# A change to a kernel

A Trainium2 kernel in raw Bass. Each change is traced through the code before it is run; then its result is given, and at the end why.

## The inputs

From the reference program:

~~~python
D_MODEL = 1024
BATCH = 1
SEQ = 256
DEPTH = 2
DEC_BATCH = 8
DEC_SEQ = 4
PAST_LEN = 2048
PAGE_SIZE = 128
N_A_LAYERS = (DEPTH + 1) // 2
N_B_LAYERS = DEPTH // 2
N_VRES = max(N_B_LAYERS - 1, 0)
CHUNK = 128
A_WIDTH = 2 * D_MODEL
A_GROUPS = 8
A_GROUP_DIM = A_WIDTH // A_GROUPS
HEAD_DIM = 64
N_HEADS = D_MODEL // HEAD_DIM
LORA_W = 64
LORA_A = 64
LORA_V = 32
LORA_G = 160
D_FF = 2816
N_EXPERTS = 8
TOP_K = 2
RMS_EPS = 1e-6
LN_EPS = 1e-5
GN_EPS = 64e-5
kernel_name = "gmlp_chunk_rwkv7_hybrid_step"
~~~

The reference program's inputs, by name, type and shape:

~~~text
x_prompt: float32 [1, 256, 1024]
x_sample: float32 [8, 4, 1024]
state_shift: float32 [1, 8, 1024]
state_wkv: float32 [1, 8, 16, 64, 64]
norm_mix_g: float32 [2, 1024]
norm_ffn_g: float32 [2, 1024]
norm_out_g: float32 [1024]
a_w_in: float32 [1, 1024, 4096]
a_b_in: float32 [1, 4096]
a_ln_g: float32 [1, 2048]
a_ln_b: float32 [1, 2048]
a_w_s: float32 [1, 8, 128, 128]
a_b_s: float32 [1, 8, 128]
a_w_out: float32 [1, 2048, 1024]
b_mu: float32 [1, 6, 1024]
b_w_rkv: float32 [1, 3, 1024, 1024]
b_w0: float32 [1, 1024]
b_w1: float32 [1, 1024, 64]
b_w2: float32 [1, 64, 1024]
b_a0: float32 [1, 1024]
b_a1: float32 [1, 1024, 64]
b_a2: float32 [1, 64, 1024]
b_v0: float32 [0, 1024]
b_v1: float32 [0, 1024, 32]
b_v2: float32 [0, 32, 1024]
b_g1: float32 [1, 1024, 160]
b_g2: float32 [1, 160, 1024]
b_k_k: float32 [1, 1024]
b_k_a: float32 [1, 1024]
b_r_k: float32 [1, 16, 64]
b_lnx_g: float32 [1, 1024]
b_lnx_b: float32 [1, 1024]
b_w_out: float32 [1, 1024, 1024]
f_w_gate: float32 [1, 1024, 2816]
f_w_up: float32 [1, 1024, 2816]
f_w_down: float32 [1, 2816, 1024]
m_router: float32 [1, 1024, 8]
m_w_gate: float32 [1, 8, 1024, 2816]
m_w_up: float32 [1, 8, 1024, 2816]
m_w_down: float32 [1, 8, 2816, 1024]
~~~

## The kernel

This version passes the check below. Parts that the changes do not touch are left out, as marked.

~~~python
from contextlib import ExitStack
import concourse.bass as bass
from concourse import mybir
ALU = mybir.AluOpType
ACT = mybir.ActivationFunctionType
AX_X = mybir.AxisListType.X
F32 = mybir.dt.float32
F32R = mybir.dt.float32r
I32 = mybir.dt.int32
U32 = mybir.dt.uint32
P = 128
D, DC = 1024, 8
NP_, NB, NS = 256, 8, 4
SMP = NB * NS
T = NP_ + SMP
TILES = ((0, 128), (128, 128), (256, 32))
AW, AC = 2048, 16
G = 8
FF, FC = 2816, 22
H, HD = 16, 64
LW, LG = 64, 160
E_, CAP = 8, 96
# ... lines 23 to 34 left out
def trunk_kernel(nc, a, out):
    with ExitStack() as ctx:
# ... lines 37 to 40 left out
        banks = [ctx.enter_context(nc.psum_tensor(f"bank{i}", [P, 512], F32)) for i in range(8)]
# ... lines 42 to 45 left out
        ident = sb("ident", [P, P])
# ... lines 47 to 107 left out
        hH, hL = [sb(name, [P, FC, CAP], F32R) for name in ("hH", "hL")]
        with nc.sbuf_tensor("ytk", [P, 3, 2, D], F32) as ytk:
# ... lines 110 to 112 left out
        xgH, xgL = [sb(name, [P, DC, 2 * CAP], F32R) for name in ("xgH", "xgL")]
# ... lines 114 to 116 left out
        yS = sb("yS", [P, D])
# ... lines 118 to 120 left out
        Sx = sb("Sx", [P, 3, 2 * CAP])
        Sx0 = sb("Sx0", [P, 3, CAP], F32R)
        Dh = nc.dram_tensor("token_rows", (T, D), F32, kind="Internal").ap()
        Dy = nc.dram_tensor("expert_rows", (E_ * CAP + 1, D), F32, kind="Internal").ap()
        def view(off, n, pattern=None, parts=P, mem=None, **kw):
            v = (arena if mem is None else mem)[0:parts, off:off + n]
            return v.rearrange(pattern, **kw) if pattern else v
        def tokens(off, chunks=DC):
            return view(off, chunks * T, "p (c t) -> p c t", c=chunks)
        def slot(i, pattern, parts=P, n=SLOT, off=0, **kw):
            return view(i * SLOT + off, n, pattern, parts=parts, **kw)
        B = [RING * SLOT + DC * T * k for k in range(10)]
        TOK = B[9] + DC * T
        CHN = TOK + 9 * D
# ... lines 135 to 154 left out
        wsT = view(CHN, G * P, "p (g t) -> p g t", g=G)
        wsraw = view(CHN + G * P, G * P, "p (g t) -> p g t", g=G)
        wsS = view(CHN + 2 * G * P, G * SMP, "p (g t) -> p g t", g=G)
        lnst = view(CHN + 2 * G * P + G * SMP, 3 * 4 * 6, "p (i q s) -> p i q s", i=3, q=4)
        lnmv = view(CHN + 2 * G * P + G * SMP + 72, 6, "p (i s) -> p i s", i=3)
        lnrs = view(CHN + 2 * G * P + G * SMP + 78, 6, "p (i s) -> p i s", i=3)
        xstat = view(CHN + 2 * G * P + G * SMP + 84, 9, "p (k i) -> p k i", k=3)
# ... lines 162 to 175 left out
        ysq = view(CHN + 1024, 4 * T, "p (c t) -> p c t", c=4)
# ... lines 177 to 185 left out
        St = view(CHN, 2 * 512, "p (b c i) -> p b c i", b=2, c=DC)
        W1 = view(CHN + 1024, D, "p (x c i) -> p x c i", x=2, c=DC)
        Us = view(CHN + 2048, D, "p (x c i) -> p x c i", x=2, c=DC)
        mskW = view(CHN + 3072, 512, "p (m t) -> p m t", m=4)
        lvlW = view(CHN + 3584, 6 * 256, "p (l x t) -> p l x t", l=6, x=2)
        msk = view(CHN + 5120, 256, "p (m t) -> p m t", m=4)
        lvl = view(CHN + 5376, 768, "p (l x t) -> p l x t", l=6, x=2)
        lw1 = view(CHN + 3072, T, parts=LW)
        la1 = view(CHN + 3072 + T, T)[LW:P]
        lg1 = view(CHN + 6144, 2 * T, "p (k t) -> p k t", k=2)
        segm = view(CHN + 6144 + 2 * T, T)
        pc = view(CHN + 7008, 96, "p (c s) -> p c s", c=DC)
        pcn = view(CHN + 7104, 96, "p (c s) -> p c s", c=DC)
        id64 = view(CHN + 7200, 64)
        mskS = view(CHN + 7424, 2 * SMP, "p (r t) -> p r t", parts=2 * SMP, r=2)
        bmask = view(CHN + 7552, NB, parts=2 * SMP)
        router = view(CHN + 7560, 64, "p (k e) -> p k e", k=DC)
        lastc = view(CHN, 72, "p (c n) -> p c n", c=DC)
        shrow = view(CHN + 128, D, parts=1 + NB)
        nat = [view(o, 512, "p (q h j) -> p q h j", q=NB // 2, h=2) for o in
               (B[9], B[9] + 512, B[9] + 1024, B[9] + 1536, CHN + 7680, CHN + 8192, B[0] + 5888, B[0] + 6400)]
        S0 = [view(o + 512 * q, 512, "p (b i) -> p b i", b=NB) for o in (B[6], B[0] + 2304) for q in range(4)]
        KBx = view(B[8], 2048, "p (k x b j) -> p k x b j", parts=2 * SMP, k=2, x=2, b=NB)
        MSq = view(CHN + 3072, D, "p (h r t) -> p h r t", parts=2 * SMP, h=H, r=2)
        W1q = view(CHN + 4096, 512, parts=2 * SMP)
        Qs = view(CHN + 4608, 256, "p (q r t) -> p q r t", q=4, r=2)
        XTq, Xq, T1q = [view(B[0] + 4352 + 512 * k, 512, "p (h t) -> p h t", parts=2 * SMP, h=H) for k in range(3)]
        SB = slice(SMP, 2 * SMP)
        wkvo = view(CHN + 1024 + 4 * T, 512, "p (c j) -> p c j", c=DC)
        def eview(off, n, pattern=None, parts=P, **kw):
            return view(off, n, pattern, parts=parts, mem=emem, **kw)
        tri = eview(0, P)
        slots_i = eview(128, CAP)
        exp_i = eview(224, E_)
        rbase = 256
        def rt3(k, dt=F32):
            v_ = eview(rbase + 32 * k, 27, "p (i e) -> p i e", i=3)
            return v_ if dt is F32 else v_.bitcast(dt)
        top, topi, topf = rt3(1), rt3(2, U32), rt3(3)
        oh1, oh2, chosen, place, wts = rt3(4), rt3(5), rt3(6), rt3(7), rt3(8)
        most = eview(rbase + 300, 2)
        most_i = eview(rbase + 302, 1).bitcast(I32)
        tokid = eview(rbase + 304, 3)
        pk = eview(rbase + 308, 6, "p (i k) -> p i k", i=3)
        pk1, pk2, pk3 = [eview(rbase + 316 + 8 * k, 6, "p (i k) -> p i k", i=3) for k in range(3)]
        ci = eview(rbase + 340, 6, "p (i k) -> p i k", i=3).bitcast(I32)
        ixi = eview(rbase + 348, E_).bitcast(I32)
        ost = eview(rbase + 356, 9, "p (k i) -> p k i", k=3)
        w7 = eview(rbase + 476, 9, "p (k i) -> p k i", k=3)
        ost2 = eview(rbase + 486, 3)
        lnT, rinvT, slot_w = eview(760, 3), eview(764, 3), eview(768, 1, parts=CAP)
        sq3 = tokens(36096)
# ... lines 238 to 244 stand in the diff
        tsel = eview(rbase + 416, 48, "p (i k e) -> p i k e", i=3, k=2)
        S = {}
        for name in """const pool_order vec_in x_in wsS_in vec_ready tr_ready xt_ready sq_ready
            norm_sum rms_ready rinv_ready h_ready f_hi f_lo f_xh f_xl bias_lo sq_sum gr_ready ws_tr ws_copied ws_masked z_ready gelu_done
            v_tr v_evac v_aggr std_ready v_rstd v_norm mix_ready mix_done ao_ready ffg_ready ffu_ready
# ... lines 250 to 254 left out
            gn_root gn_add g_ready yg_ready wo_ready r_const edge_rows r_logit r_chain r_exp r_sel r_pos r_most x0_rows x0_high
            h_tr h_act h_dve e_sx e_ix e_it e_rows e_xtr e_xga e_xgd e_piece e_hi e_lo e_sg e_he e_htr e_hh e_hl e_ya e_yd
            e_yout hrow_out c_chain c_idx c_in c_add o_next o_std chunkv_out y_out q_pe q_act q_dve q_pool exp_ready scaled r_done rows_in
            vec2_in x_sq x_scaled last_sx""".split():
# ... lines 259 to 280 left out
        for c in range(DC):
            for hf in range(2):
                piece([(lambda s: fring[:, s, 0:11 * P].rearrange("p (k n) -> p k n", k=11),
                        w_d[:, 11 * hf:11 * hf + 11, P * c:P * c + P])], "f_lo", W_LO + 22 + 2 * c + hf + 1)
# ... lines 285 to 289 left out
        piece([(lambda s: slot(s, None, parts=LW, n=D), a["b_w2"][0]),
# ... lines 291 to 296 left out
        piece([(lambda s: slot(s, None, n=D), a["b_g2"][0, 0:P]),
               (lambda s: slot(s, None, parts=LG - P, n=D, off=D), a["b_g2"][0, P:LG])], "g_ready", DC)
# ... lines 299 to 329 left out
        def norm_root(k):
            nc.scalar.wait_ge(S["norm_sum"], k)
            nc.scalar.activation(rt[:, :], banks[6][:, 0:T], ACT.Sqrt, bias=eps[:, 0:1],
                                 scale=1.0 / D).then_inc(S["rms_ready"], 1)
        def norm_act(k, sq):
# ... lines 335 to 337 left out
            nc.scalar.activation(rt[:, :], banks[6][:, 0:T], ACT.Ln, bias=eps[:, 0:1],
                                 scale=1.0 / D).then_inc(S["rms_ready"], 1)
            nc.scalar.wait_ge(S["rms_ready"], k)
            nc.scalar.activation(rinv[:, :], rt[:, :], ACT.Exp, scale=-0.5).then_inc(S["rinv_ready"], 1)
# ... lines 342 to 459 left out
        def _(sp):
# ... lines 461 to 512 left out
            def y_store(rd, e):
                sp.wait_ge(S["e_ya"], rd * E_ + (e + 1))
                sp.wait_ge(S["e_yd"], rd * E_ + (e + 1))
                sp.dma_start(Dy[CAP * e:CAP * e + CAP, :], yS[0:CAP, :]).then_inc(S["e_yout"], 16)
# ... lines 517 to 527 left out
            def rows_store():
                for i, (t0, n) in enumerate(TILES):
                    sp.wait_ge(S["h_act"], 7 + i)
                    sp.dma_start(Dh[t0:t0 + n, :], hrow[i][0:n, :]).then_inc(S["hrow_out"], 16)
# ... lines 532 to 555 left out
        def _(pool):
# ... lines 557 to 669 left out
            g.memset(chosen, 0.0).then_inc(S["r_const"], 1)
            g.memset(place, 0.0).then_inc(S["r_const"], 1)
# ... lines 672 to 683 left out
            for e in (LAST, E_):
                pool.dma_start(Dy[CAP * e:CAP * e + 1, :], yS[0:1, :]).then_inc(S["edge_rows"], 16)
# ... lines 686 to 696 left out
            g.tensor_tensor(wL[:, hslot(1), :], ering[:, eslot(1), :], wH[:, hslot(1), :].bitcast(F32),
                            ALU.subtract).then_inc(S["e_lo"], 1)
# ... lines 699 to 704 left out
            def e_round(rd):
# ... lines 706 to 715 left out
                if rd:
                    pool.wait_ge(S["e_yout"], rd * 16 * E_ + 16 * LAST)
                    pool.wait_ge(S["e_piece"], rd * ALL + ALL)
                else:
                    pool.wait_ge(S["e_yout"], 16 * LAST)
# ... lines 721 to 739 left out
        def _(act):
# ... lines 741 to 743 left out
            for i, (_, n) in enumerate(TILES):
# ... lines 745 to 750 left out
                nc.scalar.activation(xstat[0:n, 1, i:i + 1], xstat[0:n, 0, i:i + 1], ACT.Sqrt, bias=eps[0:n, 0:1],
                                     scale=1.0 / D).then_inc(S["std_ready"], 1)
# ... lines 753 to 845 left out
            for hf in range(2):
                act.wait_ge(S["end_tr"], hf + 1)
# ... lines 848 to 898 left out
            s_.activation(kkT, kkT, ACT.Exp, scale=-0.5).then_inc(S["kn_root"], 1)
            act.wait_ge(S["scan_ready"], DC + 1)
            s_.activation(dT, dT, ACT.Exp, scale=-DECAY).then_inc(S["exp_ready"], 1)
            act.wait_ge(S["kk_chain"], DC + 2)
            s_.activation(kkT, t1T, ACT.Exp, scale=-DECAY).then_inc(S["exp_ready"], 1)
            act.wait_ge(S["exp_ready"], 2)
            s_.activation(t1T, t1T, ACT.Exp, scale=DECAY).then_inc(S["exp_ready"], 1)
# ... lines 906 to 911 left out
            for st in steps:
# ... lines 913 to 982 left out
                elif k == "gv":
                    c = st[1]
                    act.wait_ge(S["gn_var"], c + 1)
                    s_.activation(rstd[:, c, :], banks[4 + c % 2][:, 0:T], ACT.Ln, bias=eps[:, 2:3], scale=1.0 / HD) \
# ... lines 987 to 990 left out
                elif k == "gx":
                    act.wait_ge(S["gn_root"], DC)
                    for c in range(DC):
                        s_.activation(rstd[:, c, :], rstd[:, c, :], ACT.Exp, scale=-0.5).then_inc(S["gn_root"], 1)
# ... lines 995 to 1001 left out
            def e_x_high(rd, e):
                for j in range(2):
                    act.wait_ge(S["e_xtr"], rd * 2 * E_ + (2 * e + j + 1))
                    s_.activation(xgH[:, 4 * j:4 * j + 4, CAP * (e % 2):CAP * (e % 2) + CAP],
                                  banks[2 + j][:, 0:4 * CAP].rearrange("p (c s) -> p c s", c=4),
                                  ACT.Copy).then_inc(S["e_xga"], 1)
            def e_result(rd, e):
# ... lines 1009 to 1013 left out
                s_.activation(yS[0:CAP, 0:512], banks[4][0:CAP, :], ACT.Copy).then_inc(S["e_ya"], 1)
# ... lines 1015 to 1046 left out
            for rows, lo, hi in ((P, 0, 2), (SMP, 2, 3)):
                s_.activation(lnT[0:rows, lo:hi], banks[2][0:rows, lo:hi], ACT.Ln, bias=eps[0:rows, 0:1],
                              scale=1.0 / D).then_inc(S["rms_ready"], 1)
            act.wait_ge(S["rms_ready"], 4)
            for rows, lo, hi in ((P, 0, 2), (SMP, 2, 3)):
                s_.activation(rinvT[0:rows, lo:hi], lnT[0:rows, lo:hi], ACT.Exp, scale=-0.5).then_inc(S["rinv_ready"], 1)
# ... lines 1053 to 1055 left out
            for i, (_, n) in enumerate(TILES):
                s_.activation(wts[0:n, i, 1:2], wts[0:n, i, 0:1], ACT.Exp, scale=rinvT[0:n, i:i + 1]).then_inc(S["r_exp"], 1)
# ... lines 1058 to 1061 left out
            def e_round(rd):
# ... lines 1063 to 1066 left out
                for g in range(ALL):
# ... lines 1068 to 1070 left out
                    if i in SILU_AT:
# ... lines 1072 to 1076 left out
                        if main(rd) and e == 0:
                            act.wait_ge(S["r_exp"], 4)
                            s_.activation(sgE[:, 0:w], banks[0][0:CAP, 0:w], ACT.Silu, scale=slot_w).then_inc(S["e_sg"], 1)
                        else:
                            s_.activation(sgE[:, 0:w], banks[0][0:CAP, 0:w], ACT.Silu).then_inc(S["e_sg"], 1)
                    if i in HID_AT:
# ... lines 1083 to 1085 left out
                        s_.activation(hH[:, 4 * q:4 * q + nb, :], banks[6 + q % 2][:, 0:nb * CAP]
# ... lines 1087 to 1089 left out
                    if main(rd) and g in (4, 5, 6):
                        n = TILES[g - 4][1]
                        act.wait_ge(S["h_dve"], g - 3)
                        s_.activation(hrow[g - 4][0:n, :], hrow[g - 4][0:n, :], ACT.Copy, scale=rinvT[0:n, g - 4:g - 3]) \
                            .then_inc(S["h_act"], 1)
# ... lines 1095 to 1100 stand in the diff
                    if g + 2 < ALL and not (main(rd) and g == 0):
                        e_w_high(rd, g + 2)
# ... lines 1103 to 1113 stand in the diff
                    act.wait_ge(S["c_add"], ps * 6 + 12)
                    e_round(ps + 1)
                act.wait_ge(S["c_add"], 24)
                for i, (_, n) in enumerate(TILES):
                    s_.activation(ytk[0:n, i, 1, :], xtk[0:n, i, :], ACT.Square, accum_out=ost[0:n, 0, i:i + 1]) \
                        .then_inc(S["o_std"], 1)
                    act.wait_ge(S["o_std"], 2 * i + 1)
# ... lines 1121 to 1128 stand in the diff
                    s_.activation(ytk[0:n, i, 1, 0:512], xtk[0:n, i, 0:512], ACT.Square, accum_out=ost[0:n, 0, i:i + 1]) \
# ... lines 1130 to 1136 stand in the diff
                        .then_inc(S["o_std"], 1)
                    act.wait_ge(S["o_std"], 3 + 2 * i + 1)
                    act.wait_ge(S["o_next"], 11 + i + 1)
                    s_.activation(ost[0:n, 1, i:i + 1], ost2[0:n, i:i + 1], ACT.Sqrt, bias=ost[0:n, 0, i:i + 1], scale=1.0 / D) \
                        .then_inc(S["o_std"], 1)
                for i in (1, 2):
# ... lines 1143 to 1145 left out
                    s_.activation(ytk[0:n, i, 0, 0:512], ytk[0:n, i, 0, 0:512], ACT.Copy, scale=ost[0:n, 2, i:i + 1]) \
                        .then_inc(S["h_act"], 1)
        @block.vector
        def _(dve):
# ... lines 1150 to 1172 left out
            def a_w_low(n):
# ... lines 1174 to 1176 left out
                v.tensor_tensor(low, raw, inW[n % 3].bitcast(F32), ALU.subtract).then_inc(S["f_lo"], 1)
            def o_w_low(c):
# ... lines 1179 to 1181 left out
                v.tensor_tensor(low, raw, outW[c % 3].bitcast(F32), ALU.subtract).then_inc(S["f_lo"], 1)
# ... lines 1183 to 1188 left out
            def v_scale(i):
                n = TILES[i][1]
                dve.wait_ge(S["rows_in"], 64)
                v.scalar_tensor_tensor(out=vtok[0:n, i, :], in0=vtok[0:n, i, :], scalar=lnmv[0:n, i, 0:1],
                                       in1=lnG[0:n, :], op0=ALU.subtract, op1=ALU.mult).then_inc(S["v_rstd"], 1)
# ... lines 1194 to 1201 left out
            for c in range(DC):
                dve.wait_ge(S["h_ready"], c + 1)
                v.scalar_tensor_tensor(out=inL[:, c, :], in0=banks[c][:, 0:T], scalar=vcol("norm_mix_g", c), in1=inH[:, c, :].bitcast(F32),
                                       op0=ALU.mult, op1=ALU.subtract).then_inc(S["f_xl"], 1)
            for n in range(1, 32):
                a_w_low(n)
                if n == 21:
                    for hf in range(2):
                        dve.wait_ge(S["ws_tr"], hf + 1)
                        v.tensor_copy(wsT[:, 4 * hf:4 * hf + 4, :], banks[4 + hf][:, :].rearrange("p (g t) -> p g t", g=4)) \
# ... lines 1212 to 1242 left out
            v.tensor_tensor(bsL[:, :, :], bsB, bsH[:, :, :].bitcast(F32), ALU.subtract).then_inc(S["bias_lo"], 1)
            o_w_low(0)
            dve.wait_ge(S["gelu_done"], 32)
            for c in range(AC + 1):
# ... lines 1247 to 1251 left out
                if c:
                    dve.wait_ge(S["f_xh"], c)
                    v.tensor_tensor(vL[:, c - 1, :], vP[:, c - 1, :], vH[:, c - 1, :].bitcast(F32), ALU.subtract).then_inc(S["f_xl"], 1)
            def f_w_low(n):
                dve.wait_ge(S["f_hi"], W_LO + n + 1)
                w = f_words(n)
                v.tensor_tensor(fw[n % FRING][1][:, 0:w], fring[:, (F_GU + n) % RING, 0:w],
                                fw[n % FRING][0][:, 0:w].bitcast(F32), ALU.subtract).then_inc(S["f_lo"], 1)
            def f_x_low(c):
                dve.wait_ge(S["f_xh"], X_HI + c + 1)
                v.scalar_tensor_tensor(out=fxL[:, c, :], in0=xT[:, c, :], scalar=vcol("norm_ffn_g", c),
                                       in1=fxH[:, c, :].bitcast(F32), op0=ALU.mult, op1=ALU.subtract).then_inc(S["f_xl"], 1)
# ... lines 1264 to 1314 left out
            v.tensor_tensor(xxT[:, :, 1:NP_], hT[:, :, 0:NP_ - 1], hT[:, :, 1:NP_], ALU.subtract).then_inc(S["xx_ready"], 1)
# ... lines 1316 to 1319 left out
            v.tensor_tensor(xs[:, :, :, 0], shift, hs[:, :, :, 0], ALU.subtract).then_inc(S["xx_ready"], 1)
# ... lines 1321 to 1325 left out
            def kv_w_low(j):
                dve.wait_ge(S["f_hi"], KV_HI + j + 1)
                v.tensor_tensor(lowW[(KV + j) % RING][:, :], slot((KV + j) % RING, None), kvW[j % 3][:, :].bitcast(F32),
                                ALU.subtract).then_inc(S["f_lo"], 1)
# ... lines 1330 to 1365 left out
            v.tensor_tensor(dT, t1T, dT, ALU.subtract).then_inc(S["scan_ready"], 1)
# ... lines 1367 to 1498 left out
            def e_w_low(rd, g):
                dve.wait_ge(S["e_hi"], rd * ALL + (g + 1))
                v.tensor_tensor(wL[:, hslot(g), :], ering[:, eslot(g), :], wH[:, hslot(g), :].bitcast(F32),
                                ALU.subtract).then_inc(S["e_lo"], 1)
            def row_low(n):
# ... lines 1504 to 1506 left out
                v.tensor_tensor(dst[:, 512 * q:512 * q + 512], banks[ROWS_AT[n]][0:TILES[i][1], :],
                                src[:, 512 * q:512 * q + 512].bitcast(F32), ALU.subtract).then_inc(S["f_xl"], 1)
# ... lines 1509 to 1537 left out
            for k, dst in ((0, oh1), (1, oh2)):
                step(v.tensor_tensor(dst[:, :, 0:8], bc(exp_i, 1, [P, 3, E_]), topf[:, :, k:k + 1].to_broadcast([P, 3, E_]),
                                     ALU.is_equal))
            steps_done()
            v.tensor_tensor(chosen[:, :, 0:8], oh1[:, :, 0:8], oh2[:, :, 0:8], ALU.add).then_inc(S["r_sel"], 1)
            v.tensor_tensor(wts[:, :, 0:1], top[:, :, 1:2], top[:, :, 0:1], ALU.subtract).then_inc(S["r_sel"], 1)
# ... lines 1544 to 1546 left out
            link(v.tensor_copy(place[:, :, 0:8], banks[4][:, 32:56].rearrange("p (i e) -> p i e", i=3)))
            for i, (_, n) in enumerate(TILES):
                v.tensor_scalar(Sx0[0:n, i, :], slots_i[0:n, :], place[0:n, i, 0:1], chosen[0:n, i, 0:1],
                                ALU.is_equal, ALU.mult).then_inc(S["e_sx"], 1)
            row_low(5)
            def choice_tokens(i):
                n = TILES[i][1]
                for k in range(2):
                    v.scalar_tensor_tensor(out=tsel[0:n, i, k, :], in0=exp_i[0:n, :], scalar=topf[0:n, i, k:k + 1],
                                           in1=tokid[0:n, i:i + 1].to_broadcast([n, E_]), op0=ALU.is_equal,
                                           op1=ALU.mult).then_inc(S["e_sx"], 1)
            def choice_place(i):
                n = TILES[i][1]
                for k in range(2):
                    step(v.scalar_tensor_tensor(out=psel[0:n, i, k, :], in0=exp_i[0:n, :], scalar=topf[0:n, i, k:k + 1],
                                                in1=place[0:n, i, 0:8], op0=ALU.is_equal, op1=ALU.mult,
                                                accum_out=pk[0:n, i, k:k + 1]))
                choice_tokens(i)
            def choice_slots(tiles):
                steps_done()
                for i in tiles:
                    n = TILES[i][1]
                    for k in range(2):
                        v.tensor_scalar(Sx[0:n, i, CAP * k:CAP * k + CAP], slots_i[0:n, :], pk[0:n, i, k:k + 1], None,
                                        ALU.is_equal).then_inc(S["e_sx"], 1)
# ... lines 1572 to 1574 left out
            def e_x_low(rd, e):
                for j in range(2):
                    dve.wait_ge(S["e_xga"], rd * 2 * E_ + (2 * e + j + 1))
                    o = CAP * (e % 2)
                    v.tensor_tensor(xgL[:, 4 * j:4 * j + 4, o:o + CAP],
                                    banks[2 + j][:, 0:4 * CAP].rearrange("p (c s) -> p c s", c=4),
                                    xgH[:, 4 * j:4 * j + 4, o:o + CAP].bitcast(F32), ALU.subtract).then_inc(S["e_xgd"], 1)
            def e_result(rd, e):
# ... lines 1583 to 1587 left out
                v.tensor_copy(yS[0:CAP, 512:1024], banks[5][0:CAP, :]).then_inc(S["e_yd"], 1)
            def c_index(rd):
                base = 0 if main(rd) else rd * 4 + 1
                trash = (LAST if main(rd) else E_) * CAP
# ... lines 1592 to 1598 left out
                if main(rd):
                    v.scalar_tensor_tensor(out=pk2, in0=topf[:, :, 0:2], scalar=float(LAST), in1=pk2, op0=ALU.is_lt,
# ... lines 1601 to 1606 left out
            def last_slots():
                for i, (_, n) in enumerate(TILES):
                    for k in range(2):
                        v.scalar_tensor_tensor(out=w7[0:n, k, i:i + 1], in0=topf[0:n, i, k:k + 1], scalar=float(LAST),
                                               in1=wts[0:n, i, 3 + k:4 + k], op0=ALU.is_equal, op1=ALU.mult) \
                            .then_inc(S["o_next"], 1)
                dve.wait_ge(S["o_next"], 6)
                for i, (_, n) in enumerate(TILES):
# ... lines 1615 to 1622 stand in the diff
                dve.wait_ge(S["c_in"], 16 * (j + 1))
                if k:
# ... lines 1625 to 1636 stand in the diff
                n = TILES[i][1]
                dve.wait_ge(S["c_add"], 6 + i + 1)
                v.tensor_tensor(ytk[0:n, i, 0, 0:512], xtk[0:n, i, 0:512], outg[0:n, 0:512], ALU.mult) \
                    .then_inc(S["o_next"], 1)
            def combine(rd):
# ... lines 1642 to 1658 left out
            for hf in range(2):
                dve.wait_ge(S["x0_rows"], hf + 1)
                v.tensor_tensor(hS[:, hf, :], banks[6 + hf][0:CAP, :],
                                gainB[0:CAP, 512 * hf:512 * hf + 512], ALU.mult).then_inc(S["x0_high"], 1)
# ... lines 1663 to 1665 left out
            def e_round(rd):
# ... lines 1667 to 1673 left out
                for g in range(ALL):
# ... lines 1675 to 1706 left out
                    if i in HID_AT:
# ... lines 1708 to 1710 left out
                        v.tensor_tensor(hL[:, 4 * q:4 * q + nb, :], banks[6 + q % 2][:, 0:nb * CAP]
                                        .rearrange("p (j s) -> p j s", j=nb), hH[:, 4 * q:4 * q + nb, :].bitcast(F32),
                                        ALU.subtract).then_inc(S["e_hl"], 1)
                    if main(rd) and e == LAST:
# ... lines 1715 to 1728 left out
            with dve.If(dve.value_load(most_i[0:1, 0:1], min_val=0, max_val=T) > CAP):
                add_last(0)
                add_last(1)
                with dve.Fori(0, 2) as ps:
                    dve.wait_ge(S["c_add"], ps * 6 + 12)
                    dve.wait_ge(S["c_in"], ps * 96 + 96)
                    v.tensor_scalar(place, place, float(-CAP), None, ALU.add).then_inc(S["o_next"], 1)
                    v.tensor_scalar(pk, pk, float(-CAP), None, ALU.add).then_inc(S["o_next"], 1)
# ... lines 1737 to 1740 left out
                    v.reciprocal(ost[0:n, 2, i:i + 1], ost[0:n, 1, i:i + 1]).then_inc(S["r_chain"], 1)
                    dve.wait_ge(S["r_chain"], r_first + i + 1)
                    v.scalar_tensor_tensor(out=ytk[0:n, i, 0, :], in0=xtk[0:n, i, :], scalar=ost[0:n, 2, i:i + 1],
                                           in1=outg[0:n, :], op0=ALU.mult, op1=ALU.mult).then_inc(S["h_dve"], 1)
            with dve.Else():
# ... lines 1746 to 1751 stand in the diff
                        .then_inc(S["o_next"], 1)
                    add_half(1, i)
                for i, (_, n) in enumerate(TILES):
                    dve.wait_ge(S["o_std"], 3 + 2 * i + 2)
                    link(v.reciprocal(ost[0:n, 2, i:i + 1], ost[0:n, 1, i:i + 1]))
# ... lines 1757 to 1761 left out
        def _(pe):
# ... lines 1763 to 1765 left out
            t.transpose(banks[7][:, 0:P], vecrows[:, 0, :], ident[:, :]).then_inc(S["tr_ready"], 1)
            for i, (t0, n) in enumerate(TILES):
                pe.wait_ge(S["x_scaled"], 2 * i + 2)
                for c in range(DC):
                    if i == 0 and c == 7:
                        pe.wait_ge(S["vec_ready"], 1)
                    mm = t.transpose(banks[c][:, t0:t0 + n], xnrow[0:n, i, P * c:P * c + P], ident[0:n, 0:n])
# ... lines 1773 to 1780 left out
            def v_transposes(q):
# ... lines 1782 to 1784 left out
                for i, (t0, n) in enumerate(TILES):
                    for j in range(4):
                        mm = t.transpose(banks[(4, 5, 7)[i]][0:n, P * j:P * j + P], vT[:, 4 * q + j, t0:t0 + n],
                                         ident[:, :])
# ... lines 1789 to 1793 left out
            for n in range(16):
# ... lines 1795 to 1807 left out
                if n == 9:
                    pe.wait_ge(S["v_evac"], 12)
                    pe.wait_ge(S["vec2_in"], 16 * 8)
                    for g_ in range(G):
                        mm = t.transpose(banks[4 + g_ // 4][:, P * (g_ % 4):P * (g_ % 4) + P], wsraw[:, g_, :], ident[:, :])
# ... lines 1813 to 1815 left out
                    t.transpose(banks[7][:, 0:VEC_N - P], vecrows[0:VEC_N - P, 1, :], ident[0:VEC_N - P, 0:VEC_N - P]) \
# ... lines 1817 to 1819 left out
                if 11 <= n < 15:
# ... lines 1821 to 1823 left out
                    for c in (2 * n - 22, 2 * n - 21):
                        if c >= 2:
                            pe.wait_ge(S["xt_ready"], c - 1)
                        for i, (t0, rows) in enumerate(TILES):
                            mm = t.transpose(banks[4 + c % 2][:, t0:t0 + rows], xtok[0:rows, i, P * c:P * c + P],
                                             ident[0:rows, 0:rows])
# ... lines 1830 to 1834 left out
            for c in range(AC):
# ... lines 1836 to 1839 left out
                t.matmul(banks[c % 4][:, 0:T], onesR[:, :], bsH[:, c // 2, :], start=True, stop=False, skip_group_check=True)
                t.matmul(banks[c % 4][:, 0:T], onesR[:, :], bsL[:, c // 2, :], start=False, stop=False, skip_group_check=True)
                for i, (t0, n) in enumerate(TILES):
                    w = wsT[:, c // 2, :] if i < 2 else wsS[0:SMP, c // 2, :]
                    mm = t.matmul(banks[c % 4][:, t0:t0 + n], vtok[0:n, i, P * c:P * c + P], w,
                                  start=False, stop=True, skip_group_check=True)
# ... lines 1846 to 1877 left out
            for n in range(22, FPIECES):
                c, hf = (n - 22) // 2, n % 2
# ... lines 1880 to 1888 left out
                for k in range(11):
                    if c == 0:
                        pe.wait_ge(S["f_xl"], X_LO + DC + 11 * hf + k + 1)
# ... lines 1892 to 1942 left out
            def to_tokens(m):
# ... lines 1944 to 1949 left out
                for n in range(6 * m, 6 * m + 6):
# ... lines 1951 to 1953 left out
                    t0, rows = TILES[i]
# ... lines 1955 to 2020 left out
            for st in steps:
                k = st[0]
                if k == "score":
# ... lines 2024 to 2031 left out
                    for p in (2 * g_, 2 * g_ + 1):
                        for m, src in enumerate((kT, aT)):
                            for h2, ch in ((0, 0), (1, 1), (0, 1), (1, 0)):
                                o, t0 = 256 * (p % 2), 128 * i + 64 * ch
# ... lines 2036 to 2325 left out
            def row_logits(c):
                pe.wait_ge(S["xt_ready"], 3 * DC + c + 1)
                for i, (t0, n) in enumerate(TILES):
                    mm = t.matmul(banks[4][0:n, 8 * i:8 * i + 8], xT[:, c, t0:t0 + n], router[:, c, :],
                                  start=(c == 0 and i == 0), stop=(c == DC - 1), skip_group_check=True)
                return mm
            def row_transposes(n):
                i, q = n % 3, n // 3
                t0, rows = TILES[i]
                pe.wait_ge(S["xt_ready"], 3 * DC + 4 * q + 4)
                for j in range(4):
                    mm = t.transpose(banks[ROWS_AT[n]][0:rows, P * j:P * j + P], xT[:, 4 * q + j, t0:t0 + rows], ident[:, :])
# ... lines 2338 to 2358 left out
            for i, (_, n) in enumerate(TILES):
                for j in range(i + 1):
                    nj = TILES[j][1]
                    lhs = tri[0:n, 0:n] if j == i else ones[0:nj, 0:n]
                    mm = t.matmul(banks[4][0:n, 32 + 8 * i:40 + 8 * i], lhs, chosen[0:nj, j, 0:8],
                                  start=first, stop=(j == i), skip_group_check=True)
# ... lines 2365 to 2368 left out
            for c in (0, DC - 1):
                for i, (t0, n) in enumerate(TILES):
                    mm = t.matmul(banks[2][0:n, i:i + 1], sq3[:, c, t0:t0 + n], ones[:, 0:1],
                                  start=(c == 0 and i == 0), stop=(c > 0), skip_group_check=True)
            mm.then_inc(S["norm_sum"], 1)
            def e_index(rd):
                pe.wait_ge(S["e_sx"], rd * 6 + 15)
                for i, (_, rows) in enumerate(TILES):
                    for k in range(2):
                        mm = t.matmul(banks[3][0:CAP, 500:500 + E_], Sx[0:rows, i, CAP * k:CAP * k + CAP], tsel[0:rows, i, k, :],
# ... lines 2379 to 2382 left out
            for hf in range(2):
                for i, (_, n) in enumerate(TILES):
                    if hf == 0:
                        pe.wait_ge(S["e_sx"], i + 1)
                    for name, base, src in (("f_xh", ROW_XH, (xrH, xsH)), ("f_xl", ROW_XL, (xrL, xsL))):
                        pe.wait_ge(S[name], base + 3 * hf + i + 1)
                        rows = src[1][:, :] if i == 2 else src[0][:, i, :]
                        mm = t.matmul(banks[6 + hf][0:CAP, :], Sx0[0:n, i, :], rows[:, 512 * hf:512 * hf + 512],
                                      start=(i == 0 and name == "f_xh"), stop=(i == 2 and name == "f_xl"))
                mm.then_inc(S["x0_rows"], 1)
            def e_tokens(rd, e):
# ... lines 2394 to 2397 left out
                for c in range(DC):
                    if main(rd) and e == 0 and c % 4 == 0:
                        pe.wait_ge(S["x0_high"], c // 4 + 1)
                    mm = t.transpose(banks[2 + c // 4][:, CAP * (c % 4):CAP * (c % 4) + CAP],
                                     hS[:, c // 4, P * (c % 4):P * (c % 4) + P] if main(rd) and e == 0 else
                                     xrow[:, e % 2, P * c:P * c + P], ident[0:CAP, 0:CAP])
                    if c % 4 == 3:
                        mm.then_inc(S["e_xtr"], 1)
            def product(dst, lhs, rhs, start, stop):
                for m, (l, r) in enumerate(((0, 0), (0, 1), (1, 0))):
                    mm = t.matmul(dst, lhs[l], rhs[r], start=(start and m == 0), stop=(stop and m == 2),
                                  skip_group_check=True)
                return mm
            def e_hidden(rd, e, q):
# ... lines 2412 to 2414 left out
                for j in range(4 if q < 5 else 2):
                    mm = t.transpose(banks[6 + q % 2][:, CAP * j:CAP * j + CAP], hS[:, q % 2, P * j:P * j + P],
                                     ident[0:CAP, 0:CAP])
                mm.then_inc(S["e_htr"], 1)
            def down(g, k, hf):
                i = g % EPIECES
                r = i - 22
                w2 = [x[:, hslot(g), :].rearrange("p (k n) -> p k n", k=2) for x in (wH, wL)]
                return product(banks[4 + hf][0:CAP, :], [x[:, 2 * r + k, :] for x in (hH, hL)],
# ... lines 2424 to 2432 stand in the diff
                    return down(g, 1, 0)
                down(g, 0, 0)
# ... lines 2435 to 2442 stand in the diff
            def e_round(rd):
                if not main(rd):
                    e_index(rd)
                e_tokens(rd, 0)
                if main(rd):
                    pe.wait_ge(S["rinv_ready"], 4)
                    for i, (_, n) in enumerate(TILES):
                        mm = t.matmul(banks[4][0:CAP, 100:101], Sx0[0:n, i, :].bitcast(F32), rinvT[0:n, i:i + 1],
                                      start=(i == 0), stop=(i == 2))
                    mm.then_inc(S["r_pos"], 1)
                for g in range(ALL):
# ... lines 2454 to 2463 left out
                    if i == 22 and (not main(rd) or e):
                        pe.wait_ge(S["e_ya"], rd * E_ + e)
                        pe.wait_ge(S["e_yd"], rd * E_ + e)
                    pe.wait_ge(S["e_lo"], rd * ALL + (g + 1))
                    if i < 22:
# ... lines 2469 to 2471 left out
                        for k in range(kn):
                            kk = kn * half + k
                            mm = product(banks[b][0:CAP, 0:w], [x[:, kk, o:o + CAP] for x in (xgH, xgL)],
                                         [x[:, k, :] for x in w2], kk == 0, kk == DC - 1)
                    else:
                        r = i - 22
                        pe.wait_ge(S["e_hl"], rd * 6 * E_ + (6 * e + r // 2 + 1))
                        if main(rd) and e == LAST and i >= 31:
# ... lines 2480 to 2483 left out
                        for k in range(2):
                            for hf in range(2):
                                mm = down(g, k, hf)
# ... lines 2487 to 2489 left out
                    if main(rd) and g == 2:
                        for j in range(3):
                            nj = TILES[j][1]
                            mm = t.matmul(banks[5][:, 64:72], ones[0:nj, :], chosen[0:nj, j, 0:8], start=(j == 0), stop=(j == 2))
                        mm.then_inc(S["r_pos"], 1)
                    if main(rd) and g == 12:
                        e_index(rd)
                    if i == 25 and e < E_ - 1:
                        e_tokens(rd, e + 1)
# ... lines 2499 to 2508 stand in the diff
            with pe.If(pe.value_load(most_i[0:1, 0:1], min_val=0, max_val=T) > CAP):
                with pe.Fori(0, 2) as ps:
                    e_round(ps + 1)
OUTS = {"y_prompt": (1, NP_, D), "y_sample": (NB, NS, D), "chunk_v": (1, NB, NS, AW), "shift_prompt": (1, 1, D),
        "wkv_prompt": (1, 1, H, HD, HD), "shift_sample": (1, NB, D), "wkv_sample": (1, NB, H, HD, HD)}
# ... lines 2514 to 2529 left out
~~~

## The check

Each version is built for the chip and then run in the instruction-level simulator with its race detector on. The run must end, and the outputs must be finite and agree with the reference within bounds. A version can fail by a data race, a semaphore race, a deadlock, NaN or inf, wrong values, a read of memory that it has not written, or a refusal by the build. The simulator fills memory that was never written with NaN and refuses most reads of bytes that still belong to an earlier tile. The race detector takes semaphore waits and drains, with what follows from them, as order. Queue order serves between TensorE's matmuls and transposes, except in the row-tile case below; on another engine it does not order a compute instruction's write after an earlier compute instruction's read, whatever the distance. It also counts as data races, when nothing orders them, two engines on one PSUM bank and 32-partition quadrant, reads included; two matmuls from different row tiles of one tiling mode into one bank and quadrant; and two Pool instructions in which different Q7 cores both read or both write the same 16 partitions, the cores being counted from each operand's start partition. A wait on an engine's compute instruction covers its earlier compute instructions. Most reads of SBUF or PSUM bytes last written under another tensor's name are refused, padding included.

## Change 1, to the kernel above

~~~diff
--- before.py
+++ after.py
@@ -238,7 +238,9 @@
         gainB = rows2[:, 0, :]
         hrow = (yS[:, :], rows2[:, 1, :], ytk_rest[:, :])
         r_first = DC + 3 * 2 + 3 + 1 + 3 * 5
-        SwT = view(CHN + 6848, T, parts=CAP)
+        SwT = Sx0[0:CAP].rearrange("p i s -> p (i s)")
+        slot_w7 = eview(769, 1, parts=CAP)
+        yH, yL = [x[0:CAP].rearrange("p c s -> p (c s)") for x in (xgH, xgL)]
         got = (rows2[:, 0, :], rows2[:, 1, :], ytk_rest)
         LAST = E_ - 1
         psel = eview(rbase + 368, 48, "p (i k e) -> p i k e", i=3, k=2)
@@ -1095,6 +1097,7 @@
                     if main(rd) and e == LAST and i == 10:
                         act.wait_ge(S["last_sx"], 4)
                         s_.activation(SwT, banks[2][0:CAP, 0:T], ACT.Copy).then_inc(S["last_sx"], 1)
+                        s_.activation(slot_w7, banks[2][0:CAP, T:T + 1], ACT.Copy).then_inc(S["last_sx"], 1)
                     if main(rd) and e == LAST and i == 24:
                         s_.activation(w7[:, 2, 0:1], eps[:, 0:1], ACT.Sqrt)
                         act.wait_ge(S["e_yout"], 16 * LAST)
@@ -1103,11 +1106,14 @@
                 if not main(rd):
                     e_result(rd, E_ - 1)
             e_round(0)
+            def last_high(hf):
+                s_.activation(yH[:, 512 * hf:512 * hf + 512], banks[4 + hf][0:CAP, :], ACT.Copy, scale=slot_w7) \
+                    .then_inc(S[("e_ya", "e_yd")[hf]], 1)
             def last_evict():
-                act.wait_ge(S["last_sx"], 6)
-                s_.activation(yS[0:CAP, 0:512], banks[4][0:CAP, :], ACT.Copy).then_inc(S["e_ya"], 1)
+                act.wait_ge(S["last_sx"], 7)
+                last_high(0)
                 act.wait_ge(S["e_piece"], ALL)
-                s_.activation(yS[0:CAP, 512:1024], banks[5][0:CAP, :], ACT.Copy).then_inc(S["e_yd"], 1)
+                last_high(1)
             with act.If(act.value_load(most_i[0:1, 0:1], min_val=0, max_val=T) > CAP):
                 last_evict()
                 with act.Fori(0, 2) as ps:
@@ -1121,8 +1127,8 @@
                     s_.activation(ost[0:n, 1, i:i + 1], ost[0:n, 0, i:i + 1], ACT.Sqrt, bias=eps[0:n, 0:1], scale=1.0 / D) \
                         .then_inc(S["o_std"], 1)
             with act.Else():
-                act.wait_ge(S["last_sx"], 6)
-                s_.activation(yS[0:CAP, 0:512], banks[4][0:CAP, :], ACT.Copy).then_inc(S["e_ya"], 1)
+                act.wait_ge(S["last_sx"], 7)
+                last_high(0)
                 s_.activation(w7[:, 2, 0:1], eps[:, 0:1], ACT.Sqrt)
                 for i, (_, n) in enumerate(TILES):
                     act.wait_ge(S["c_add"], 6 + i + 1)
@@ -1130,7 +1136,7 @@
                         .then_inc(S["o_std"], 1)
                     if i == 0:
                         act.wait_ge(S["e_piece"], ALL)
-                        s_.activation(yS[0:CAP, 512:1024], banks[5][0:CAP, :], ACT.Copy).then_inc(S["e_yd"], 1)
+                        last_high(1)
                 for i, (_, n) in enumerate(TILES):
                     act.wait_ge(S["c_add"], 9 + i + 1)
                     s_.activation(ytk[0:n, i, 1, 512:D], xtk[0:n, i, 512:D], ACT.Square, accum_out=ost2[0:n, i:i + 1]) \
@@ -1615,8 +1621,8 @@
                     v.tensor_tensor(w7[0:n, 2, i:i + 1], w7[0:n, 0, i:i + 1], w7[0:n, 1, i:i + 1], ALU.add).then_inc(S["o_next"], 1)
                 dve.wait_ge(S["o_next"], 9)
                 for i, (_, n) in enumerate(TILES):
-                    v.tensor_scalar(Sx[0:n, i, 0:CAP], slots_i[0:n, :], place[0:n, i, LAST:LAST + 1], w7[0:n, 2, i:i + 1],
-                                    ALU.is_equal, ALU.mult).then_inc(S["last_sx"], 1)
+                    v.tensor_scalar(Sx[0:n, i, 0:CAP], slots_i[0:n, :], place[0:n, i, LAST:LAST + 1],
+                                    chosen[0:n, i, LAST:LAST + 1], ALU.is_equal, ALU.mult).then_inc(S["last_sx"], 1)
             def add_got(j):
                 i, k = j // 2, j % 2
                 n = TILES[i][1]
@@ -1625,12 +1631,18 @@
                     dve.wait_ge(S["c_add"], j)
                 v.scalar_tensor_tensor(out=xtk[0:n, i, :], in0=got[j % 3][0:n, :], scalar=wts[0:n, i, 3 + k:4 + k],
                                        in1=xtk[0:n, i, :], op0=ALU.mult, op1=ALU.add).then_inc(S["c_add"], 1)
+            def last_low(hf):
+                dve.wait_ge(S[("e_ya", "e_yd")[hf]], E_)
+                v.scalar_tensor_tensor(out=yL[:, 512 * hf:512 * hf + 512], in0=banks[4 + hf][0:CAP, :], scalar=slot_w7,
+                                       in1=yH[:, 512 * hf:512 * hf + 512].bitcast(F32), op0=ALU.mult, op1=ALU.subtract) \
+                    .then_inc(S["x0_high"], 1)
             def add_last(hf):
+                last_low(hf)
                 for i in range(3):
                     add_half(hf, i)
             def add_half(hf, i):
                 n = TILES[i][1]
-                dve.wait_ge(S["last_sx"], (6, 9)[hf] + i + 1)
+                dve.wait_ge(S["last_sx"], (7, 10)[hf] + i + 1)
                 v.tensor_tensor(xtk[0:n, i, 512 * hf:512 * hf + 512], banks[(0, 2, 6)[i] + hf][0:n, :],
                                 xtk[0:n, i, 512 * hf:512 * hf + 512], ALU.add).then_inc(S["c_add"], 1)
             def last_gain(i):
@@ -1746,6 +1758,7 @@
                 add_last(0)
                 last_gain(1)
                 last_gain(2)
+                last_low(1)
                 for i, (_, n) in enumerate(TILES):
                     dve.wait_ge(S["o_std"], i + 1)
                     v.tensor_scalar(ost[0:n, 0, i:i + 1], ost[0:n, 0, i:i + 1], 1.0 / D, RMS_EPS, ALU.mult, ALU.add) \
@@ -2424,9 +2437,14 @@
                                [x[:, k, 512 * hf:512 * hf + 512] for x in w2],
                                i == 22 and k == 0, i == 32 and k == 1)
             def last_combine(hf):
+                pe.wait_ge(S[("e_ya", "e_yd")[hf]], E_)
                 for t_, (t0, n) in enumerate(TILES):
-                    t.matmul(banks[(0, 2, 6)[t_] + hf][0:n, :], SwT[:, t0:t0 + n], yS[0:CAP, 512 * hf:512 * hf + 512],
-                             start=True, stop=True).then_inc(S["last_sx"], 1)
+                    t.matmul(banks[(0, 2, 6)[t_] + hf][0:n, :], SwT[:, t0:t0 + n], yH[:, 512 * hf:512 * hf + 512],
+                             start=True, stop=False)
+                pe.wait_ge(S["x0_high"], 3 + hf)
+                for t_, (t0, n) in enumerate(TILES):
+                    t.matmul(banks[(0, 2, 6)[t_] + hf][0:n, :], SwT[:, t0:t0 + n], yL[:, 512 * hf:512 * hf + 512],
+                             start=False, stop=True).then_inc(S["last_sx"], 1)
             def last_down(g):
                 if g % EPIECES == 31:
                     down(g, 0, 0)
@@ -2435,8 +2453,6 @@
                 down(g, 1, 0).then_inc(S["last_sx"], 1)
                 down(g - 1, 0, 1)
                 down(g - 1, 1, 1)
-                pe.wait_ge(S["last_sx"], 5)
-                pe.wait_ge(S["e_ya"], E_)
                 last_combine(0)
                 down(g, 0, 1)
                 return down(g, 1, 1)
@@ -2499,10 +2515,12 @@
                     if main(rd) and e == LAST and i == 8:
                         pe.wait_ge(S["last_sx"], 3)
                         for t_, (t0, n) in enumerate(TILES):
-                            mm = t.transpose(banks[2][0:CAP, t0:t0 + n], Sx[0:n, t_, 0:CAP], ident[0:n, 0:n])
+                            t.transpose(banks[2][0:CAP, t0:t0 + n], Sx[0:n, t_, 0:CAP], ident[0:n, 0:n])
+                        for t_, (t0, n) in enumerate(TILES):
+                            mm = t.matmul(banks[2][0:CAP, T:T + 1], Sx[0:n, t_, 0:CAP], w7[0:n, 2, t_:t_ + 1],
+                                          start=(t_ == 0), stop=(t_ == 2), skip_group_check=True)
                         mm.then_inc(S["last_sx"], 1)
                 if main(rd):
-                    pe.wait_ge(S["e_yd"], E_)
                     last_combine(1)
             e_round(0)
             pe.wait_ge(S["r_most"], 2)
~~~

### Trace

1. Hunks in order.
   - Views: `SwT` moves from the arena to `Sx0[0:CAP]` (96 x 288, F32R). `slot_w7` takes emem column 769. `yH` and `yL` are flat views of `xgH` and `xgL`.
   - ACT, i == 10: a second copy, bank 2 column 288 to `slot_w7`, adds one `last_sx`.
   - ACT: `last_high(hf)` replaces the two `yS` evictions, in `last_evict` and in the Else branch. The `last_sx` wait goes from 6 to 7.
   - DVE `last_slots`: the factor `w7` becomes `chosen`.
   - DVE: new `last_low(hf)` writes `yL` and increments `x0_high`. `add_half` bases become 7 and 10.
   - DVE Else: `last_low(1)` goes in after `last_gain(2)`.
   - PE: `last_combine` runs in two passes, yH then yL. Waits on `last_sx` 5, `e_ya` and `e_yd` leave the callers. Three N=1 matmuls go to bank 2 column 288.

2. `last_sx` counts. DVE gives 3, PE's last column matmul makes 4, ACT's two copies and `down(g, 1, 0).then_inc` make 7 in either order. Can another increment meet ACT's wait for 7? The combine's increments come after `pe.wait_ge(S["e_ya"], E_)`, and `e_ya` reaches 8 only through `last_high(0)`, after 7. The combine then gives 8, 9, 10 and 11, 12, 13, which match `(7, 10)[hf] + i + 1`. The removed wait for 5 is implied by `e_ya`.

3. `x0_high`: the hS loop gives 2, `last_low(0)` 3, `last_low(1)` 4. PE waits for `3 + hf`, so 3 and 4. All come from DVE. `e_ya` gets 7 from `e_result` and one from `last_high(0)`, making 8. `e_yd` likewise reaches 8.

4. Could the Else branch deadlock? DVE runs `last_low(0)` on e_ya 8; PE finishes hf 0, and DVE gives c_add 7 to 9. ACT squares tile 0 at c_add 7, waits for `e_piece` ALL, then runs `last_high(1)`. DVE's `last_low(1)` follows e_yd 8, and PE's second combine follows x0_high 4. No cycle stands in the printed lines.

5. Column matmul. `w7[0:n, 2, t_]` is complete because each DVE `last_sx` follows `o_next` 9. ACT's dummy Sqrt into `w7[:, 2, 0:1]` at i == 24 follows its own wait for `last_sx` 4 at i == 10, so the PE read is over. `start` on column 288 clears bits and not data, as the Trainium skill's PSUM page states, so the transposes in columns 0 to 287 survive. Column 288 lies inside the 512-column bank.

6. Operands. `SwT` holds zeros and ones, exact in F32R. `last_low` has one PSUM tensor input (bank 4 or 5), with `yH` and the scalar in SBUF at partition 0. The skill's limit of one PSUM tensor input is kept. `slot_w7` has its ACT writer before the wait for 7, and its DVE reader waits for `e_ya`. The emem width is on a left-out line.

7. Sx0 and xgH/xgL reuse. The printed PE reads of `Sx0` (x0 rows, the rinvT product) precede the increment to 4 that ACT waits for. The last reads of `xgH` and `xgL` are the gate and up matmuls with i < 22, before `down(g, 1, 0)`, so ACT at 7 and DVE at e_ya 8 follow them.

8. What else lives in those bytes? `with nc.sbuf_tensor("ytk", [P, 3, 2, D], F32) as ytk:` closes before `xgH, xgL = [sb(...)]` at the outer indentation, yet `ytk` is used at the end of the kernel. Its space is released, so xgH starts where ytk started, unless the left-out lines 110 to 112 shift it. Offsets from that base, per partition:
   - xgH: 8 x 192 x 4 = 6144 bytes, 0 to 6143. xgL: 6144 to 12287.
   - yH: 0 to 4095. yL: 6144 to 10239, its second half 8192 to 10239.
   - ytk[0, 0]: 0 to 4095. ytk[0, 1]: 4096 to 8191. ytk[1, 0, 0:512]: 8192 to 10239.

9. Does a ytk write meet a live yH or yL? ACT's Square of tile 0 into `ytk[0:n, 0, 1, 0:512]` covers 4096 to 6143, which is xgH beyond yH: clear. Its second-half Square covers 6144 to 8191, yL's first half, and waits for c_add 10, after PE's hf 0 reads: clear. `yH` shares ytk[0, 0], and only tiles 1 and 2 show a `last_gain` call before `last_low(1)`.

10. Tile 1 remains. In Else DVE runs `add_last(0)`, then `last_gain(1)`, which writes `ytk[0:n, 1, 0, 0:512]`, bytes 8192 to 10239 of partitions 0 to 127. The added `last_low(1)` then writes `yL[:, 512:1024]`, the same bytes 8192 to 10239 of partitions 0 to 95. The gained rows of prompt tokens 128 to 223 are replaced by low parts.

11. Is the product written again before use? ACT's final loop, `for i in (1, 2)`, reads `ytk[0:n, i, 0, 0:512]` and scales it in place. The only printed writer of that half before it in Else is `last_gain(1)`. For partitions 0 to 95 the last writer is now xgL by name, so the check's rule on another tensor's bytes refuses the read. Without that rule the values would be wrong.

12. Does the If branch avoid it? There the printed writes of full `ytk` rows come after c_add 24, beyond both combines. Else is taken when no expert has more than 96 tokens; 288 tokens with two choices average 72 per expert, so Else is likely but rests on the inputs. Both DVE writes are on one queue, and a race there is less certain than the refused read.

13. Weighing: semaphore totals, banks and operand kinds close. The fault met first is the overwritten half of ytk tile 1, certain on every schedule of Else given the stack-like placement of xgH at ytk's start. The forecast is a refused read of ytk bytes last written as xgL, with wrong values as the lesser alternative and a shifted layout as the way to a pass.

Verdict before the run: it reads memory that it has not written, or goes out of bounds (chance of passing: 24 in 100).

### Result

The version failed with a data race.

~~~text
RaceCondition: Single-core race (core 0)
WRITE(xgL) without proper synchronization with prior op WRITE(ytk) which is DVE instruction #1003, but this WRITE is only synchronized with DVE instructions through #1001.
Prior Instruction I-10247 : DVE TensorTensor wait:S[c_add]>=9 out=[dt.float32@ytk_set+4096:[[6144, 32], [1, 512]]] in=[dt.float32@xtk_set+2048:[[3072, 32], [1, 512]], dt.float32@outg_set:[[1024, 32], [1, 512]]] op=AluOpType.mult  update:S[o_next]++1
Current Instruction I-10249 : DVE TensorScalarPtr wait:S[e_yd]>=8 out=[dt.float32r@xgL_set+512:[[1536, 96], [1, 512]]] in=[dt.float32@bank5_set:[[512, 96], [1, 512]], dt.float32@emem_set+769:[[1024, 96], [1, 1]], dt.float32@xgH_set+512:[[1536, 96], [1, 512]]] op0=AluOpType.mult reverse0=False op1=AluOpType.subtract reverse1=False apply_transpose=False is_tensor_scalar_addr=False is_scalar_tensor_tensor=True is_tensor_tensor_scan=False negate_second_output=False  update:S[x0_high]++1
~~~

## Trying a fix

Step 10 has the right kind of overlap but the wrong tile. The prior write, I-10247, is `last_gain(2)`: 32 rows, `c_add` 9, 512 elements at `ytk_set+4096`. I-10249 is the added `last_low(1)`, writing 96 rows at `xgL_set+512`. So `xgL` likely starts near element 3584 of `ytk`, with 2048 elements ahead of `xgH`. On DVE nothing orders the two writes, #1003 being beyond #1001, and `yL` would replace the gained rows. A wait between them would cure only the race. The gain must follow PE's last read of `yL`, which `last_sx` 13 proves and `add_half(1, 2)` awaits. Moving `last_gain(2)` after that loop keeps the views. On that layout `last_gain(1)` covers the first half of `yH`, already consumed.

~~~diff
--- before.py
+++ after.py
@@ -1758,5 +1758,4 @@
                 add_last(0)
                 last_gain(1)
-                last_gain(2)
                 last_low(1)
                 for i, (_, n) in enumerate(TILES):
@@ -1765,4 +1764,5 @@
                         .then_inc(S["o_next"], 1)
                     add_half(1, i)
+                last_gain(2)
                 for i, (_, n) in enumerate(TILES):
                     dve.wait_ge(S["o_std"], 3 + 2 * i + 2)
~~~

The wait for `last_sx` 13 now orders `last_gain(2)` behind `last_low(1)` and PE's reads. `o_next` becomes 10 for the first gain, 11 to 13 for the scalars and 14 for the second gain. ACT's waits for 12, 13 and 14 still cover every producer, and ACT passes 14 before the final loop. DVE needs nothing of ACT's second loop, so no deadlock appears. Left-out placement and final-gain lines remain the risk. Chance of passing: 83 in 100.

The patched version passed the check.

The run confirms that the race on `ytk` tile 2 is gone and that the moved `o_next` increment brings no deadlock or refused read; it was not run on a chip. The patch cures the fault: `last_gain(2)` now follows PE's last read of `yL`. It gives up that gain's place before the second half. The try's sentence that DVE needs nothing of ACT's second loop holds only up to the moved gain: DVE's reciprocals after it wait for `o_std` counts that this loop gives. The gain stands before those waits, so `o_next` 14 does not depend on them. The byte offset of `xgL` and the fate of `last_gain(1)` rest on left-out lines. No other printed place needs mending.

## Why change 1 failed

The deciding rule comes from the message and the check: one DVE queue does not order two overlapping writes, so a wait or a drain has to. Before the change the last expert's rows went to `yS`, and these lines wrote nothing to `xgL` beside the gains.

A chip would be harmed: in either order one result is lost, either ytk rows that the final `for i in (1, 2)` loop scales or low parts that PE multiplies.

The trace in hindsight. Step 12 went wrong: "Both DVE writes are on one queue, and a race there is less certain than the refused read". Queue order was taken as order between two DVE writes. The check names only TensorE as served by queue order; the race detector takes waits and drains, and `last_low` waits only for `e_yd`. The VectorE skill page likewise says the DRAIN does not make a same-engine read after a write safe. The race is met at the write, before any refused read, so a data race should have been ranked above a refused read.

Steps 8 to 11 found the right reuse and the right kind of partner, but assumed xgH at ytk's start. The message puts xgL more than 12288 and less than 16384 bytes past it, so the half written by `last_low(1)` meets tile 2, and not tile 1's bytes 8192 to 10239. The clearances in step 9 and "certain on every schedule" in step 13 lose their ground with that placement.

To carry over. When a write is moved into a buffer that shares bytes with a closed `with` allocation still in use, check that waits or drains order it against every read and write under the old name. Include those on the same engine's queue, except between TensorE's matmuls and transposes outside the row-tile case.
